# A change to a kernel

A Trainium2 kernel in Tile. Each change is traced through the code before it is run; then its result is given, and at the end why.

## The inputs

From the reference program:

~~~python
D_MODEL = 2048
BATCH = 1
SEQ = 256
DEPTH = 2
HEAD_DIM = 128
GRID_W = 64
NA_HEADS = 8
NA_WIDTH = NA_HEADS * HEAD_DIM
NA_WIN_R = 8
NA_WIN_C = 16
WA_HEADS = 8
WA_KV_HEADS = 2
WA_WIDTH = WA_HEADS * HEAD_DIM
WA_KV_WIDTH = WA_KV_HEADS * HEAD_DIM
WA_WINDOW = 128
WA_BLOCK = 128
MIX_WIDTH = NA_WIDTH + WA_WIDTH
PROJ_SPLITS = (NA_WIDTH, NA_WIDTH, NA_WIDTH, WA_WIDTH, WA_KV_WIDTH, WA_KV_WIDTH)
PROJ_WIDTH = sum(PROJ_SPLITS)
D_FF = 5632
CONV_W = 3
ROPE_THETA = 10000.0
EPS = 1e-6
NEG = -1e30
kernel_name = "hybrid_na_swa_convffn_encoder"
_drawn_inputs = setup_inputs
def setup_inputs(seed: int = 0) -> dict:
    key = jax.random.key(seed)
    ks = jax.random.split(key, 20)
    f32 = jnp.float32
    nrm = lambda k, shp, sc: jax.random.normal(k, shp, f32) * sc
    centre = jnp.zeros((CONV_W, 1), f32).at[CONV_W // 2].set(1.0)
    return {
        "x": nrm(ks[0], (BATCH, SEQ, D_MODEL), 1.0),
        "positions": jnp.arange(SEQ, dtype=jnp.int32),
        "ln1_g": 1.0 + nrm(ks[1], (DEPTH, D_MODEL), 0.02),
        "w_in": nrm(ks[2], (DEPTH, D_MODEL, PROJ_WIDTH), D_MODEL ** -0.5),
        "qn_a": 1.0 + nrm(ks[3], (DEPTH, HEAD_DIM), 0.02),
        "kn_a": 1.0 + nrm(ks[4], (DEPTH, HEAD_DIM), 0.02),
        "rpb": nrm(ks[5], (DEPTH, NA_HEADS, 2 * NA_WIN_R - 1, 2 * NA_WIN_C - 1), 0.1),
        "qn_b": 1.0 + nrm(ks[6], (DEPTH, HEAD_DIM), 0.02),
        "kn_b": 1.0 + nrm(ks[7], (DEPTH, HEAD_DIM), 0.02),
        "sink": nrm(ks[8], (DEPTH, WA_HEADS), 0.5),
        "on_a": 1.0 + nrm(ks[9], (DEPTH, NA_WIDTH), 0.02),
        "on_b": 1.0 + nrm(ks[10], (DEPTH, WA_WIDTH), 0.02),
        "w_out": nrm(ks[11], (DEPTH, MIX_WIDTH, D_MODEL), 0.5 * MIX_WIDTH ** -0.5),
        "ln2_g": 1.0 + nrm(ks[12], (DEPTH, D_MODEL), 0.02),
        "w_up": nrm(ks[13], (DEPTH, D_MODEL, 2 * D_FF), D_MODEL ** -0.5),
        "conv_w": centre[None] + nrm(ks[14], (DEPTH, CONV_W, 2 * D_FF), 0.3),
        "conv_b": nrm(ks[15], (DEPTH, 2 * D_FF), 0.01),
        "w_down": nrm(ks[16], (DEPTH, D_FF, D_MODEL), 0.5 * D_FF ** -0.5),
    }
def setup_inputs(seed=0):
    import zlib
    import numpy as np
    out = dict(_drawn_inputs(seed))
    spreads = {}
    factors = {'ln1_g': 2.709,
     'qn_a': 8.0,
     'kn_a': 8.0,
     'qn_b': 7.474,
     'kn_b': 7.626,
     'sink': 8.0,
     'on_a': 5.636,
     'on_b': 5.418,
     'ln2_g': 4.459,
     'conv_b': 8.0}
    for name, (base, spread) in spreads.items():
        noise = np.random.default_rng([zlib.crc32(name.encode()), seed]).standard_normal(out[name].shape)
        drawn = base * np.exp(spread * noise) if base else spread * noise
        out[name] = __import__('jax').numpy.asarray(drawn.astype(out[name].dtype))
    for name, factor in factors.items():
        out[name] = (out[name] * factor).astype(out[name].dtype)
    return out
~~~

## The kernel

This version passes the check below.

~~~python
import math
from contextlib import ExitStack
import numpy as np
import concourse.bass as bass
import concourse.tile as tile
from concourse import mybir
from concourse._compat import with_exitstack
from concourse.masks import make_identity
F32 = mybir.dt.float32
F32R = mybir.dt.float32r
I32 = mybir.dt.int32
AF = mybir.ActivationFunctionType
ALU = mybir.AluOpType
AX = mybir.AxisListType
P = 128
L = 2
T = 256
TT = T // P
D = 2048
KD = D // P
HD = 128
NH = 8
GRID_W = 64
WIN_R = 8
WIN_C = 16
WINDOW = 128
FF = 5632
NF = FF // P
FG = 4
CHUNKS = (8, 8, 8, 8, 12)
MIDS = 17
NB = 4
EPS = 1e-6
NEG = -1e30
JOBS = ("va0", "kvb", "qb0", "qb1", "ka0", "qa0", "qa1", "ka1", "va1")
NJ = len(JOBS)
KW = T // 2 + WIN_C // 2 * (T // GRID_W)
SCALE = 1.0 / math.sqrt(HD)
LOAD_AHEAD = 3
SPLIT_AHEAD = 4
AHEAD_PRIO = 40
SHIFT = 48
UP_AT = 56
WARM = 14
SPARE = 3 * (("qT", 3),) + 2 * (("kT", 2),) + (("kTb", 1), ("v_a", 1))
@with_exitstack
def encoder_kernel(
    ctx: ExitStack,
    tc: tile.TileContext,
    a: dict,
    out: bass.AP,
):
    nc = tc.nc
    const = ctx.enter_context(tc.tile_pool(name="const", bufs=1))
    wp = ctx.enter_context(tc.tile_pool(name="wp", bufs=2))
    act = ctx.enter_context(tc.tile_pool(name="act", bufs=1))
    work = ctx.enter_context(tc.tile_pool(name="work", bufs=2))
    psum = ctx.enter_context(tc.tile_pool(name="psum", bufs=4, space=bass.MemoryType.PSUM))
    def load_const(name, shape, src, dt=F32):
        t = const.tile(shape, dt, name=name)
        nc.sync.dma_start(out=t, in_=src)
        return t
    x = const.tile([P, TT, D], F32, name="x")
    const.tile([P, SHIFT], F32, name="shift")
    head = const.tile([P, 2 * L * KD + 2 * T], F32, name="head")
    ln_g = head[:, 0:2 * L * KD].rearrange("p (w l k) -> p w l k", w=2, l=L)
    ident = const.tile([P, P], F32, name="ident")
    make_identity(nc, ident)
    ones = const.tile([P, P], F32, name="ones")
    nc.vector.memset(ones, 1.0)
    power = const.tile([P, TT * 4], F32, name="power")
    nc.vector.memset(power, -0.5)
    halfpi = const.tile([P, 1], F32, name="halfpi")
    nc.vector.memset(halfpi, math.pi / 2)
    def mm(ps, lhsT, rhs, start, stop):
        nc.tensor.matmul(ps, lhsT, rhs, start=start, stop=stop, skip_group_check=True)
    def rsqrt(ps, inv_n, dst, tag):
        v = work.tile(list(dst.shape), F32, name="v_" + tag, bufs=1)
        nc.vector.tensor_scalar(v, ps, inv_n, EPS, op0=ALU.mult, op1=ALU.add)
        e = power[:, 0:math.prod(dst.shape[1:])]
        if len(dst.shape) == 3:
            e = e.rearrange("p (t h) -> p t h", t=TT)
        nc.gpsimd.tensor_tensor(dst, v, e, op=ALU.pow)
    def split(hi, lo, src, scale=None):
        if scale is None:
            high = nc.scalar.activation(hi, src, AF.Copy)
            nc.vector.tensor_sub(lo, src, hi.bitcast(F32))
        else:
            high = nc.scalar.activation(hi, src, AF.Copy, scale=scale)
            nc.vector.scalar_tensor_tensor(lo, src, scale, hi.bitcast(F32),
                                           op0=ALU.mult, op1=ALU.subtract)
        return high
    def add_square(acc, src, first):
        sq = acc if first else work.tile([P, T], F32, name="sq", bufs=2)
        nc.scalar.activation(sq, src, AF.Square)
        if not first:
            nc.gpsimd.tensor_add(acc, acc, sq)
    xs = {}
    st = {}
    def prep_x(l, which, k, src):
        xs[k] = act.tile([P, 2, T], F32R, name=f"xs{k}")
        split(xs[k][:, 0], xs[k][:, 1], src, ln_g[:, which, l, k:k + 1])
    def square_x(nb):
        if nb == 0:
            st["ss"] = act.tile([P, TT, NB + 24], F32, name="ss_x")[:, :, 0:NB]
        for tt in range(TT):
            sq = work.tile([P, TT, T], F32, name="prob", bufs=2)
            nc.scalar.activation(sq.rearrange("p t n -> p (t n)"), x[:, tt, nb * 512:(nb + 1) * 512], AF.Square,
                                 accum_out=st["ss"][:, tt, nb:nb + 1])
    def turn_x(l, which, nb):
        for k in range(4 * nb, 4 * nb + 4, 2):
            ps = psum.tile([P, 2, T], F32, name="S", bufs=2)
            for j in range(2):
                for tt in range(TT):
                    nc.tensor.transpose(ps[:, j, tt * P:(tt + 1) * P], x[:, tt, (k + j) * P:(k + j + 1) * P], ident)
            for j in range(2):
                prep_x(l, which, k + j, ps[:, j, :])
    def stat_x(which):
        v = work.tile([P, TT], F32, name="ssum", bufs=2)
        nc.vector.reduce_sum(v, st["ss"], axis=AX.X)
        st["r1"] = act.tile([P, TT], F32, name="r1")
        rsqrt(v, 1.0 / D, st["r1"], "c2")
        if which == 1:
            d = work.tile([P, 4, HD], F32, name="tq", bufs=2)
            for tt in range(TT):
                nc.vector.tensor_scalar(d[:, tt], ident, st["r1"][:, tt:tt + 1], None, op0=ALU.mult)
            ps = psum.tile([P, T], F32, name="pv", bufs=1)
            mm(ps, ones, d[:, 0:TT].rearrange("p t d -> p (t d)"), True, True)
            st["r2"] = act.tile([P, T], F32, name="acc_b")
            nc.scalar.activation(st["r2"], ps, AF.Copy)
    def stat_o(grp):
        ps = psum.tile([P, TT], F32, name="pv", bufs=1)
        for tt in range(TT):
            mm(ps[:, tt:tt + 1], acc_o[grp][:, tt * P:(tt + 1) * P], ones[:, 0:1], True, True)
        st["ro"] = act.tile([P, TT], F32, name="ro", bufs=2)
        rsqrt(ps, 1.0 / (NH * HD), st["ro"], "c2")
    rope = {}
    def rope_base():
        W = [P, TT, HD // 2]
        posf = const.tile([P, TT], F32, name="posf")
        nc.vector.tensor_copy(posf, par["pos"])
        tmp = work.tile([P, 4, HD], F32, name="tq", bufs=2)
        r, k1, k2, r1 = (tmp[:, i].rearrange("p (t d) -> p t d", t=TT) for i in range(4))
        for tt in range(TT):
            nc.vector.tensor_scalar(r[:, tt], par["inv"], posf[:, tt:tt + 1], None, op0=ALU.mult)
        pieces = []
        rest = 2 * math.pi
        from fractions import Fraction
        rest = Fraction(0x6487ED5110B4611A62633145C06E, 1 << 108)
        for _ in range(8):
            m, e = math.frexp(float(rest))
            piece = math.floor(m * 128) * 2.0 ** (e - 7)
            pieces.append(piece)
            rest -= Fraction(piece)
        i2p = 1.0 / (2 * math.pi)
        def nearest(dst, src, unit):
            magic = 1.5 * 2.0 ** 23 * unit
            nc.vector.tensor_scalar(dst, src, i2p, magic, op0=ALU.mult, op1=ALU.add)
            nc.vector.tensor_scalar(dst, dst, magic, None, op0=ALU.subtract)
        def less(dst, k, c):
            nc.vector.scalar_tensor_tensor(dst, k, -c, dst, op0=ALU.mult, op1=ALU.add)
        yield
        nearest(k1, r, 4096.0)
        nc.vector.tensor_copy(r1, r)
        for c in pieces[:5]:
            less(r1, k1, c)
        yield
        nearest(k2, r1, 1.0)
        for c in pieces:
            less(r, k1, c)
            less(r, k2, c)
            yield
        nearest(k1, r, 1.0)
        yield
        for c in pieces[:5]:
            less(r, k1, c)
        nc.vector.tensor_scalar(r, r, 3.1415925, -3.1415925, op0=ALU.min, op1=ALU.max)
        sin = const.tile(W, F32, name="sin")
        cos = const.tile(W, F32, name="cos")
        nc.scalar.activation(k2, r, AF.Abs)
        nc.scalar.activation(sin, r, AF.Sin)
        nc.scalar.activation(cos, k2, AF.Sin, scale=-1.0, bias=halfpi)
        rope["sin"], rope["cos"] = sin, cos
    def load_qk_g(l):
        par["qk_g"] = act.tile([P, 4, HD], F32, name="qk_g")
        nc.sync.dma_start(out=par["qk_g"], in_=a["qk_g"][l].partition_broadcast(P))
    def rope_tables(l):
        h = HD // 2
        for n, w, s in (("q", 2, SCALE), ("k", 3, 1.0)):
            ta = act.tile([P, TT, HD], F32, name=f"ta_{n}")
            tb = act.tile([P, TT, HD], F32, name=f"tb_{n}")
            for tt in range(TT):
                g1, g2 = par["qk_g"][:, w, 0:h], par["qk_g"][:, w, h:HD]
                for dst, tr, g, sg in ((ta[:, tt, 0:h], "cos", g1, s), (ta[:, tt, h:HD], "cos", g2, s),
                                       (tb[:, tt, 0:h], "sin", g2, -s), (tb[:, tt, h:HD], "sin", g1, s)):
                    nc.vector.scalar_tensor_tensor(dst, rope[tr][:, tt], sg, g, op0=ALU.mult, op1=ALU.mult)
            rope[n] = ta, tb
        gq = act.tile([P, HD], F32, name="gq")
        nc.vector.tensor_scalar(gq, par["qk_g"][:, 0], SCALE, None, op0=ALU.mult)
        rope["ga"] = gq, par["qk_g"][:, 1]
    qT, kT, V, acc_o = {}, {}, {}, {}
    os = {}
    def evac_v(ps, cols, key):
        n = len(range(*cols.indices(512)))
        if key[0] == "b":
            V[key] = act.tile([P, 2, TT, n], F32R, name="v_b", bufs=1)
            for tt in range(TT):
                split(V[key][:, 0, tt], V[key][:, 1, tt], ps[:, tt, cols], st["r1"][:, tt:tt + 1])
            return
        v = act.tile([P, TT, n], F32, name="v_a", bufs=1)
        for tt in range(TT):
            nc.scalar.activation(v[:, tt, :], ps[:, tt, cols], AF.Copy, scale=st["r1"][:, tt:tt + 1])
        V[key] = v
    def evac_qk(ps, nh, kind):
        n = nh * HD
        grp, isq = kind[1], kind[0] == "q"
        qn = []
        ss = work.tile([P, TT, 4], F32, name="ss", bufs=2)
        for tt in range(TT):
            q = work.tile([P, 4, HD], F32, name="qtok", bufs=3)[:, :nh, :]
            nc.scalar.activation(q, ps[:, tt, :n].rearrange("p (h d) -> p h d", h=nh), AF.Copy,
                                 scale=st["r1"][:, tt:tt + 1])
            sq = work.tile([P, 4, HD], F32, name="tq", bufs=2)[:, :nh, :]
            nc.scalar.activation(sq, q, AF.Square)
            nc.vector.reduce_sum(ss[:, tt, :nh], sq, axis=AX.X)
            qn.append(q)
        if nh < 4:
            ssv = work.tile([P, TT, nh], F32, name="ssk", bufs=1)
            nc.vector.tensor_copy(ssv, ss[:, :, :nh])
            ss = ssv
        r = work.tile([P, TT, nh], F32, name=f"r_qk{nh}", bufs=2)
        rsqrt(ss, 1.0 / HD, r, f"qk{nh}")
        for tt in range(TT):
            q = qn[tt]
            nc.vector.tensor_mul(q, q, r[:, tt, :, None].to_broadcast([P, nh, HD]))
            if grp == "a":
                g = rope["ga"][0 if isq else 1]
                nc.vector.tensor_mul(q, q, g[:, None, :].to_broadcast([P, nh, HD]))
            else:
                ta, tb = rope["q" if isq else "k"]
                h = HD // 2
                t = work.tile([P, 4, HD], F32, name="tq", bufs=2)[:, :nh, :]
                nc.vector.tensor_mul(t[:, :, 0:h], q[:, :, h:HD], tb[:, tt, None, 0:h].to_broadcast([P, nh, h]))
                nc.vector.tensor_mul(t[:, :, h:HD], q[:, :, 0:h], tb[:, tt, None, h:HD].to_broadcast([P, nh, h]))
                nc.vector.tensor_mul(q, q, ta[:, tt, None, :].to_broadcast([P, nh, HD]))
                nc.vector.tensor_add(q, q, t)
        return qn
    def transpose_qk(qn, nh, store, base, bufs, tag, two_parts):
        for p in range(0, nh, 2):
            ps = psum.tile([P, 2, T], F32, name="tr", bufs=1)
            for j in range(2):
                for tt in range(TT):
                    nc.tensor.transpose(ps[:, j, tt * P:(tt + 1) * P], qn[tt][:, p + j, :], ident)
            if two_parts:
                t = [act.tile([P, 2, T], F32R, name=n, bufs=k) for n, k in ((tag, bufs), ("mid", MIDS))]
                split(*t, ps)
                for j in range(2):
                    store[base + p + j] = [w[:, j, :] for w in t]
            else:
                t = act.tile([P, 2, T], F32, name=tag, bufs=bufs)
                nc.scalar.activation(t, ps, AF.Copy)
                for j in range(2):
                    store[base + p + j] = t[:, j, :]
    sm = {}
    def load_bias(l, h):
        b = work.tile([P, TT, KW], F32, name="bias", bufs=2)
        nc.sync.dma_start(out=b, in_=a["bias"][l, h])
        sm["bias", h] = b
    def thrice(ps, w, mv, first, last):
        for i, (p, m) in enumerate(((0, 0), (1, 0), (0, 1))):
            mm(ps, w[p], mv[m], first and i == 0, last and i == 2)
    def scores(l, grp, h):
        q = qT[grp, h]
        k = kT[grp, h if grp == "a" else h // 4]
        ps = psum.tile([P, TT, T], F32, name="S", bufs=2)
        if grp == "a":
            p = prob_a[h % len(prob_a)]
            b = sm.pop(("bias", h))
            keys = [slice(tt * (T - KW), tt * (T - KW) + KW) for tt in range(TT)]
            init = 3e38
        else:
            p = work.tile([P, TT, T], F32, name="prob", bufs=2)
            b = par["mask_b"]
            keys = [slice(0, T)] * TT
            init = par["nsink"][:, l * NH + h:l * NH + h + 1]
        n = keys[0].stop
        for tt in range(TT):
            if grp == "a":
                mm(ps[:, tt, 0:n], q[:, tt * P:(tt + 1) * P], k[:, keys[tt]], True, True)
            else:
                thrice(ps[:, tt], [w[:, tt * P:(tt + 1) * P] for w in q], k, True, True)
        nm = work.tile([P, TT], F32, name="nm", bufs=3)
        rs = work.tile([P, TT], F32, name="rs", bufs=3)
        for tt in range(TT):
            nc.vector.tensor_tensor_reduce(p[:, tt, keys[tt]], ps[:, tt, 0:n], b[:, tt, :], -1.0, init,
                                           ALU.add, ALU.min, nm[:, tt:tt + 1])
        for tt in range(TT):
            nc.scalar.activation(p[:, tt, keys[tt]], p[:, tt, keys[tt]], AF.Exp, scale=-1.0,
                                 bias=nm[:, tt:tt + 1], accum_out=rs[:, tt:tt + 1])
        if grp == "b":
            es = work.tile([P, TT], F32, name="es", bufs=2)
            nc.scalar.activation(es, nm, AF.Exp, bias=par["sink"][:, l * NH + h:l * NH + h + 1])
            nc.vector.tensor_add(rs, rs, es)
        nc.vector.reciprocal(rs, rs)
        for tt in range(TT):
            nc.vector.tensor_scalar(p[:, tt, keys[tt]], p[:, tt, keys[tt]], rs[:, tt:tt + 1], None, op0=ALU.mult)
        sm[grp, h] = p
    def transpose_p(grp, h):
        p = sm.pop((grp, h))
        ps = psum.tile([P, TT, T], F32, name="tr", bufs=1)
        for kt in range(TT):
            for tt in range(TT):
                nc.tensor.transpose(ps[:, kt, tt * P:(tt + 1) * P], p[:, tt, kt * P:(kt + 1) * P], ident)
        if grp == "a":
            t = work.tile([P, TT, T], F32, name="pT", bufs=4)
            e = T - KW
            for kt in range(TT):
                nc.scalar.activation(t[:, kt, 0:KW], ps[:, kt, kt * e:kt * e + KW], AF.Copy)
        else:
            t = [work.tile([P, TT, T], F32R, name="pT", bufs=4) for _ in range(2)]
            split(*t, ps)
        sm["T", grp, h] = t
    def values(l, grp, h):
        t = sm.pop(("T", grp, h))
        ps = psum.tile([P, T], F32, name="pv", bufs=1)
        if grp == "a":
            v, c = V["a", h // 4], (h % 4) * HD
            mm(ps[:, 0:KW], v[:, 0, c:c + HD], t[:, 0, 0:KW], True, False)
            mm(ps[:, T - KW:T], v[:, 1, c:c + HD], t[:, 1, 0:KW], False, True)
        else:
            v, c = V["b", 0], (h // 4) * HD
            for kt in range(TT):
                thrice(ps, [v[:, i, kt, c:c + HD] for i in range(2)], [w[:, kt, :] for w in t], kt == 0, kt == TT - 1)
        g = 0 if grp == "a" else 1
        if h == 0:
            acc_o[grp] = act.tile([P, T], F32, name=f"acc_{grp}")
        k = g * NH + h
        os[k] = act.tile([P, 2, T], F32R, name="mid", bufs=MIDS)
        split(os[k][:, 0], os[k][:, 1], ps, par["on_g"][:, l, g, h:h + 1])
        add_square(acc_o[grp], ps, h == 0)
    quanta = []
    side = {}
    def at(q, f, *args, half=1):
        side.setdefault((q, half), []).append((f, args))
    def two(ps, w_h, w_l, mv, first, last):
        mm(ps, w_h, mv, first, False)
        mm(ps[:, 1], w_l, mv[:, 0], False, last)
    def three(ps, terms, hv, lv, first, last, apart=False):
        n = len(terms)
        order = [(x_part, w, tt) for x_part, w in ((0, hv), (1, hv), (0, lv)) for tt in range(TT)]
        if apart:
            order.sort(key=lambda o: o[2])
        for x_part, w, tt in order:
            for i, x2 in enumerate(terms):
                mm(ps[:, tt], x2[:, x_part, tt * P:(tt + 1) * P], w[:, i],
                   first and w is hv and x_part == 0 and i == 0, last and w is lv and i == n - 1)
    cur = {}
    def banks(key, first):
        if first:
            cur[key] = psum.tile([P, TT, 512], F32, name="mm", bufs=2)
        return cur[key]
    def q_win(l, j, u):
        def body(q, half, hi, lo):
            ps = banks("in", u == 0 and half == 0)
            hv, lv = (w.rearrange("p (k n) -> p k n", k=2) for w in (hi, lo))
            k = 4 * u + 2 * half
            three(ps, (xs[k], xs[k + 1]), hv, lv, k == 0, k == KD - 2)
            if half == 0:
                return
            if u == 0 and j == 0 and l > 0:
                load_qk_g(l)
            if u == 2 and j == 1:
                rope_tables(l)
            if u == 3:
                if l == 0 and j == 0:
                    at(q + 4, done_win, q, l, j, ps, half=0)
                else:
                    done_win(q, l, j, ps)
        return body
    def done_win(q, l, j, ps):
        name = JOBS[j]
        if name == "kvb":
            evac_v(ps, slice(256, 512), ("b", 0))
            qn = evac_qk(ps, 2, "kb")
            at(q + 5, transpose_qk, qn, 2, _Keyed(kT, "b"), 0, 1, "kTb", True)
        elif name[0] == "v":
            g = int(name[2])
            evac_v(ps, slice(0, 512), ("a", g))
        else:
            g = int(name[2])
            grp = name[1]
            qn = evac_qk(ps, 4, name[:2])
            at(q + 3, transpose_qk, qn, 4, _Keyed(qT if name[0] == "q" else kT, grp), 4 * g,
               3 if name[0] == "q" else 2, name[0] + "T", grp == "b")
            if name in ("qb0", "qb1", "qa0", "ka1"):
                for i in range(4):
                    h = 4 * g + i
                    s = q + 4 + i
                    if grp == "a":
                        at(s - 3, load_bias, l, h)
                    at(s, scores, l, grp, h, half=0)
                    at(s + 2, transpose_p, grp, h)
                    at(s + (4 if grp == "a" else 3), values, l, grp, h)
    def add_x(nb, ps, r=None):
        xv = x[:, :, nb * 512:(nb + 1) * 512]
        if r is None and not isinstance(ps, _Both):
            nc.vector.tensor_add(xv, xv, ps)
        elif r is None:
            for tt in range(TT):
                nc.vector.tensor_add(xv[:, tt], xv[:, tt], ps[:, tt])
        else:
            for tt in range(TT):
                nc.vector.scalar_tensor_tensor(xv[:, tt], ps[:, tt], r[:, tt:tt + 1], xv[:, tt],
                                               op0=ALU.mult, op1=ALU.add)
    def q_wout(l, grp, nb, u):
        def body(q, half, hi, lo):
            g = 0 if grp == "a" else 1
            ps = banks("out", u == 0 and half == 0)
            hv, lv = (w.rearrange("p (k n) -> p k n", k=2) for w in (hi, lo))
            h = 4 * u + 2 * half
            three(ps, (os[g * NH + h], os[g * NH + h + 1]), hv, lv, h == 0, h == NH - 2)
            if nb == 0 and u == 0 and half == 1:
                stat_o(grp)
            if u == 1 and half == 1:
                if grp == "b":
                    add_x(nb, ps, st["ro"])
                else:
                    whole_x(q, l, 1, nb, ps, st["ro"])
        return body
    def whole_x(q, l, which, nb, ps, r=None, after=(1, 0)):
        with tc.high_priority(offset=4 * AHEAD_PRIO if nb == NB - 1 else 0):
            add_x(nb, ps, r)
        at(q + after[0], square_x, nb, half=after[1])
        at(q + after[0], turn_x, l, which, nb, half=after[1])
        if nb == NB - 1:
            at(q + 1, stat_x, which)
    gs = {}
    count = {}
    def middle(l, f):
        name, bufs = "mid", MIDS
        if f >= NF - CHUNKS[-1]:
            k = count[l] = count.get(l, 0) + 1
            if k > MIDS:
                name, bufs = SPARE[k - MIDS - 1]
        if name == "v_a":
            return act.tile([P, 2, 2, T], F32R, name=name, bufs=bufs)[:, 0]
        return act.tile([P, 2, T], F32R, name=name, bufs=bufs)
    def q_up(l, f, u):
        def body(q, half, hi, lo):
            if u == 0 and half == 0:
                cur["up"] = psum.tile([P, 2, 2, T], F32, name="mm", bufs=2)
            ps = cur["up"]
            hv, lv = (w.rearrange("p (k j n) -> p k j n", k=4, j=2) for w in (hi, lo))
            for j in range(2):
                for kk in range(4):
                    k = 8 * u + 4 * half + kk
                    two(ps[:, j], hv[:, kk, j], lv[:, kk, j], xs[k], k == 0, k == KD - 1)
            if u == 1 and half == 1:
                glu(l, f, ps)
        return body
    def glu(l, f, ps):
        ux = halo[f % 2]
        r = T // GRID_W
        t = work.tile([P, 2, T], F32, name="prob", bufs=2)
        nc.scalar.activation(t, ps[:, :, 0], AF.Copy)
        nc.vector.tensor_add(t, t, ps[:, :, 1])
        nc.vector.tensor_mul(ux[:, :, r:r + T], t, st["r2"][:, None, :].to_broadcast([P, 2, T]))
        nc.gpsimd.tensor_copy(ux[:, :, 1:r], ux[:, :, T:T + r - 1])
        nc.gpsimd.tensor_copy(ux[:, :, T + r:T + 2 * r - 1], ux[:, :, r + 1:2 * r])
        y = work.tile([P, 2, T], F32, name="pT", bufs=4)
        for j in range(2):
            c = j * NF + f
            w0, w1, w2, b = (par["conv"][:, l, i, c:c + 1] for i in range(4))
            nc.scalar.activation(y[:, j, :], ux[:, j, r:r + T], AF.Identity, scale=w1, bias=b)
            for w, o in ((w0, 0), (w2, 2 * r)):
                nc.vector.scalar_tensor_tensor(y[:, j, :], ux[:, j, o:o + T], w, y[:, j, :],
                                               op0=ALU.mult, op1=ALU.add)
        nc.scalar.activation(t[:, 0, :], y[:, 0, :], AF.Silu)
        m = work.tile([P, T], F32, name="bias", bufs=2)
        nc.vector.tensor_mul(m, t[:, 0, :], y[:, 1, :])
        gs[f] = middle(l, f)
        split(gs[f][:, 0], gs[f][:, 1], m)
        ms[f] = m
        if f % 2:
            sums_mid(l, f // 2, ms.pop(f - 1), ms.pop(f))
    ms, ss = {}, {}
    def sums_mid(l, p, m1, m2):
        a, b = slice(0, P), slice(P, T)
        v = work.tile([P, 4, HD], F32, name="tq", bufs=2)
        nc.vector.tensor_add(v[:, 0], m1[:, b], m2[:, b])
        nc.vector.tensor_sub(v[:, 1], v[:, 0], m1[:, a])
        nc.vector.tensor_sub(v[:, 2], m1[:, a], m1[:, b])
        nc.vector.tensor_sub(v[:, 3], m2[:, a], v[:, 1])
        for i in range(2):
            t = middle(l, 2 * p)
            split(t[:, 0], t[:, 1], v[:, 2 * i:2 * i + 2].rearrange("p j n -> p (j n)"))
            for j in range(2):
                ss[p, 2 * i + j] = t[:, :, j * P:(j + 1) * P]
    def q_seven(l, c, i):
        f = sum(CHUNKS[:c]) + 2 * i
        p = f // 2
        n_pairs = CHUNKS[c] // 2
        a, b = slice(0, P), slice(P, T)
        def body(q, part, hi, lo):
            if i == 0 and part == 0:
                t = psum.tile([P, 2, 512], F32, name="mm", bufs=2)
                ps = {1: t[:, 0], 6: t[:, 1]}
                for n, name, k in ((5, "S", 2), (7, "S", 2), (3, "tr", 1), (4, "pv", 1)):
                    ps[n] = psum.tile([P, 512], F32, name=name, bufs=k)
                cur["seven"] = ps
            ps = cur["seven"]
            hv, lv = (w.rearrange("p (k n) -> p k n", k=2) for w in (hi, lo))
            todo = (((3, ss[p, 3]), (1, gs[f][:, :, a])),
                    ((7, ss[p, 2]), (5, ss[p, 0])),
                    ((4, gs[f + 1][:, :, b]), (6, ss[p, 1])))[part]
            for j, (n, x2) in enumerate(todo):
                for x_part, w in ((0, hv), (1, hv), (0, lv)):
                    mm(ps[n], x2[:, x_part], w[:, j], i == 0 and x_part == 0 and w is hv,
                       i == n_pairs - 1 and w is lv)
            if i == n_pairs - 1 and part == 2:
                with tc.high_priority(offset=AHEAD_PRIO):
                    add_seven(ps)
                if c == len(CHUNKS) - 1:
                    for nb in range(2):
                        leave_x(q, l, nb, (2, nb))
        return body
    def add_seven(ps):
        t = work.tile([P, 4, HD], F32, name="tq", bufs=2).rearrange("p a d -> p (a d)")
        x11, x12 = x[:, 0, 0:512], x[:, 0, 512:1024]
        x21, x_2, x2_ = x[:, 1, 0:512], x[:, :, 512:1024], x[:, 1, 0:1024].rearrange("p (j n) -> p j n", j=2)
        both = lambda v: v[:, None, :].to_broadcast([P, 2, 512])
        nc.vector.tensor_add(x11, x11, ps[1])
        nc.scalar.activation(t, ps[1], AF.Copy)
        nc.vector.tensor_add(t, t, ps[6])
        nc.vector.tensor_add(x12, x12, t)
        nc.vector.tensor_add(x12, x12, ps[3])
        nc.vector.tensor_add(x_2, x_2, both(ps[5]))
        nc.vector.tensor_add(t, t, ps[7])
        nc.vector.tensor_add(x2_, x2_, both(t))
        nc.vector.tensor_sub(x21, x21, ps[4])
    def leave_x(q, l, nb, after):
        if l + 1 < L:
            at(q + after[0], square_x, nb, half=after[1])
            at(q + after[0], turn_x, l + 1, 0, nb, half=after[1])
            if nb == NB - 1:
                at(q + after[0], stat_x, 0)
        else:
            m = slice(nb * 512, (nb + 1) * 512)
            for tt in range(TT):
                nc.sync.dma_start(out=out[:, tt, m], in_=x[:, tt, m])
    def q_plain(l, c, n=2):
        f0 = sum(CHUNKS[:c]) + (8 if n == 1 else 0)
        def body(q, half, hi, lo):
            if half == 0:
                cur["dn"] = psum.tile([P, TT, 512], F32, name="mm", bufs=2)
            ps = cur["dn"][:, 0]
            hv, lv = (w.rearrange("p (k n) -> p k n", k=2) for w in (hi, lo))
            for x_part, w in ((0, hv), (1, hv), (0, lv)):
                for i in range(2):
                    mm(ps, gs[f0 + 4 * half + 2 * i + 1][:, x_part, 0:P], w[:, i],
                       half == 0 and i == 0 and x_part == 0 and w is hv, half == n - 1 and i == 1 and w is lv)
            if half == n - 1:
                xv = x[:, 0, 0:512]
                nc.vector.tensor_add(xv, xv, ps)
        return body
    def q_down(l, c, nb, g):
        f0, nf = sum(CHUNKS[:c]), CHUNKS[c]
        def body(q, half, hi, lo):
            ps = cur["dn"]
            hv, lv = (w.rearrange("p (k n) -> p k n", k=2) for w in (hi, lo))
            i = FG * g + 2 * half
            last = l == L - 1 and c == len(CHUNKS) - 1 and nb == NB - 1
            cut = nf - FG if last else 0
            if last and i >= cut:
                if i == cut:
                    add_x(nb, ps)
                    cur["end"] = [psum.tile([P, 512], F32, name="S", bufs=2) for _ in range(TT)]
                ps = _Both(*cur["end"])
            three(ps, (gs[f0 + i], gs[f0 + i + 1]), hv, lv, i in (0, cut), i in (cut - 2, nf - 2),
                  last and i == nf - 2)
            if i < nf - 2:
                return
            if last:
                for tt in range(TT):
                    xv = x[:, tt, nb * 512:(nb + 1) * 512]
                    nc.vector.tensor_add(xv, xv, ps[:, tt])
                    for j in range(2):
                        m = slice(nb * 512 + j * 256, nb * 512 + (j + 1) * 256)
                        (nc.sync, nc.scalar)[j].dma_start(out=out[:, tt, m], in_=x[:, tt, m])
                return
            with tc.high_priority(offset=4 * AHEAD_PRIO if c == len(CHUNKS) - 1 and nb == NB - 1 else 0):
                add_x(nb, ps)
            if c == len(CHUNKS) - 1:
                leave_x(q, l, nb, (8, 0) if nb == 2 else (1, 1))
        return body
    for l in range(L):
        for j in range(NJ):
            for u in range(4):
                quanta.append((a["w_in"][l, j, u], q_win(l, j, u), ""))
        for grp in "ba":
            for nb in range(NB):
                for u in range(2):
                    quanta.append((a["w_out"][l, 0 if grp == "a" else 1, nb, u], q_wout(l, grp, nb, u), ""))
        f = 0
        for c, nf in enumerate(CHUNKS):
            end = min(sum(CHUNKS[:c + 1]) + 1, NF)
            while f < end:
                for u in range(2):
                    quanta.append((a["w_up"][l, f, u], q_up(l, f, u), "up"))
                f += 1
            down = lambda nb, g: (a["w_down"][l, sum(CHUNKS[:c]) // FG + g, nb], q_down(l, c, nb, g), "")
            seven = lambda i: (a["w_seven"][l, sum(CHUNKS[:c]) // 2 + i], q_seven(l, c, i), "seven")
            quanta.append((a["w_plain"][l, c], q_plain(l, c), ""))
            if nf == 8:
                for i in range(4):
                    quanta += [seven(i), down(2 + i // 2, i % 2)]
            else:
                quanta += [seven(0), down(2, 0), seven(1), down(2, 1), seven(2), down(2, 2)]
                quanta.append((a["w_plain"][l, c + 1], q_plain(l, c, 1), "half"))
                quanta += [seven(3), down(3, 0), seven(4), seven(5), down(3, 1), down(3, 2)]
    halves = {"seven": 3, "half": 1}
    steps = [(q, h) for q in range(len(quanta)) for h in range(halves.get(quanta[q][2], 2))]
    raw, hl, left, loads, highs = {}, {}, {}, {}, {}
    def load(q, parts=1):
        if q < len(quanta):
            raw[q] = wp.tile([P, 2048], F32, name="raw", bufs=3)
            left[q] = halves.get(quanta[q][2], 2)
            m = (1024 if quanta[q][2] == "half" else 2048) // parts
            for j in range(parts):
                loads[q] = nc.sync.dma_start(out=raw[q][:, j * m:(j + 1) * m], in_=quanta[q][0][:, j * m:(j + 1) * m])
    def split_seven(w, part, hi, lo):
        hv, lv = (t.rearrange("p (k n) -> p k n", k=2) for t in (hi, lo))
        if part == 1:
            nc.vector.tensor_sub(w[:, 1:3], w[:, 1:3], w[:, 2:4])
            nc.vector.tensor_add(w[:, 3], w[:, 3], w[:, 1])
            nc.vector.tensor_sub(w[:, 0], w[:, 3], w[:, 0])
        return split(hv, lv, (w[:, 1::2], w[:, 1:3], w[:, 0::3])[part])
    def split_w(s, parts=1):
        if s < len(steps):
            q, half = steps[s]
            kind = quanta[q][2]
            o = UP_AT if kind == "up" else 0
            hl[s] = tuple(wp.tile([P, 1024 + 64], F32R, name=t, bufs=SPLIT_AHEAD + 1)[:, o:o + 1024]
                          for t in ("whi", "wlo"))
            with tc.high_priority(offset=AHEAD_PRIO if s >= KD // 2 else 0):
                if kind == "seven":
                    highs[s] = split_seven(raw[q].rearrange("p (k n) -> p k n", k=4), half, *hl[s])
                else:
                    m = 1024 // parts
                    for j in range(parts):
                        highs[s] = split(*(t[:, j * m:(j + 1) * m] for t in hl[s]),
                                         raw[q][:, half * 1024 + j * m:half * 1024 + (j + 1) * m])
            left[q] -= 1
            if left[q] == 0:
                del raw[q]
                load(q + LOAD_AHEAD)
    xT = []
    nc.scalar.dma_start(out=head, in_=a["head"])
    for i in range(KD // 2):
        if i == 0:
            xT.append(head[:, 2 * L * KD:].rearrange("p (j t) -> p j t", j=2))
            continue
        xT.append(act.tile([P, 2, T], F32, name="mid", bufs=MIDS))
        if i < 3:
            nc.scalar.dma_start(out=xT[i], in_=a["xT"][:, 2 * i:2 * i + 2, :])
        if i == 1:
            nc.scalar.activation(const.tile([P, 1], F32, name="junk"), halfpi, AF.Copy)
    def first_x(i):
        for j in range(2):
            prep_x(0, 0, 2 * i + j, xT[i][:, j, :])
    load(0, 4)
    load(1)
    for i in range(3, KD // 2):
        nc.sync.dma_start(out=xT[i], in_=a["xT"][:, 2 * i:2 * i + 2, :])
        if i == 5:
            load(2)
    par = {}
    def load_x(nb):
        n = slice(nb * 512, (nb + 1) * 512)
        with tc.issue_after(loads[LOAD_AHEAD + nb].ins):
            nc.sync.dma_start(out=x[:, :, n], in_=a["x"][:, :, n])
    def square_first(nb):
        with tc.issue_after(highs[2 * (LOAD_AHEAD + nb) + 1].ins):
            square_x(nb)
    def load_rest():
        with tc.issue_after(loads[LOAD_AHEAD + NB].ins):
            load_small()
    def load_small():
        par["mask_b"] = xT[0]
        nc.sync.dma_start(out=par["mask_b"], in_=a["mask_b"])
        for n, shape, src in (
                ("sink", [P, L * NH], a["sink"].partition_broadcast(P)),
                ("on_g", [P, L, 2, NH], a["on_g"]),
                ("conv", [P, L, 4, 2 * NF], a["conv"])):
            par[n] = load_const(n, shape, src)
        par["nsink"] = const.tile([P, L * NH], F32, name="nsink")
        nc.vector.tensor_scalar(par["nsink"], par["sink"], -1.0, None, op0=ALU.mult)
    prob_a = []
    halo = []
    for i in range(2):
        halo.append(const.tile([P, 2, T + 2 * T // GRID_W], F32, name=f"halo{i}"))
        nc.gpsimd.memset(halo[i], 0.0)
    for i in range(3):
        prob_a.append(const.tile([P, TT, T], F32, name=f"prob_a{i}"))
        nc.gpsimd.memset(prob_a[i], 0.0)
    ps = psum.tile([P, T], F32, name="pv", bufs=1)
    for i in range(WARM):
        mm(ps[:, 0:P], ones, ones, True, True)
    for i in range(SPLIT_AHEAD):
        first_x(i)
        split_w(i, 2 if i == 0 else 1)
    for n, shape, dt, src in (
            ("pos", [P, TT], I32, a["pos"]),
            ("inv", [P, HD // 2], F32, a["inv"].partition_broadcast(P))):
        par[n] = load_const(n, shape, src, dt)
    load_qk_g(0)
    for nb in range(NB):
        at(1 + nb, load_x, nb, half=0)
        at(3 + nb, square_first, nb, half=0)
    at(7, stat_x, 0, half=0)
    at(5, load_rest)
    turn = rope_base()
    for i in range(12):
        at(4 + i // 6, next, turn, None, half=(i // 3) % 2)
    for s, (q, half) in enumerate(steps):
        if s + SPLIT_AHEAD < KD // 2:
            first_x(s + SPLIT_AHEAD)
        split_w(s + SPLIT_AHEAD)
        quanta[q][1](q, half, *hl.pop(s))
        for f, args in side.pop((q, half), []):
            f(*args)
class _Both:
    def __init__(self, *tiles):
        self.tiles = tiles
    def __getitem__(self, i):
        return self.tiles[i[1]][i[0]]
class _Keyed:
    def __init__(self, d, k):
        self.d, self.k = d, k
    def __setitem__(self, i, v):
        self.d[self.k, i] = v
def _layout(inputs):
    f = {k: np.asarray(v) for k, v in inputs.items()}
    c = np.ascontiguousarray
    o = {}
    rows = T // GRID_W
    down = np.arange(T).reshape(rows, GRID_W).T.reshape(-1)
    o["x"] = c(f["x"][0][down].reshape(TT, P, D).transpose(1, 0, 2))
    o["xT"] = c(f["x"][0][down].T.reshape(KD, P, T).transpose(1, 0, 2))
    o["pos"] = c(f["positions"][down].reshape(TT, P).T)
    d = HD
    inv = np.float32(10000.0) ** (-np.arange(0, d, 2, dtype=np.float32) / np.float32(d))
    o["inv"] = inv.astype(np.float32)
    ln_g = np.stack([f["ln1_g"], f["ln2_g"]]).reshape(2, L, KD, P).transpose(3, 0, 1, 2)
    o["head"] = c(np.concatenate([ln_g.reshape(P, -1), o["xT"][:, :2].reshape(P, -1)], 1))
    o["qk_g"] = c(np.stack([f["qn_a"], f["kn_a"], f["qn_b"], f["kn_b"]], 1))
    o["sink"] = c(f["sink"].reshape(-1))
    o["on_g"] = c(np.stack([f["on_a"], f["on_b"]], 1).reshape(L, 2, NH, P).transpose(3, 0, 1, 2))
    conv = np.concatenate([f["conv_w"], f["conv_b"][:, None]], 1)
    o["conv"] = c(conv.reshape(L, 4, 2 * NF, P).transpose(3, 0, 1, 2))
    w = f["w_in"]
    qa, ka, va, qb = (w[:, :, i * 1024:(i + 1) * 1024] for i in range(4))
    kvb = w[:, :, 4096:]
    h = slice(0, 512), slice(512, 1024)
    js = {"kvb": kvb, "qb0": qb[..., h[0]], "qb1": qb[..., h[1]], "va0": va[..., h[0]], "va1": va[..., h[1]],
          "ka0": ka[..., h[0]], "ka1": ka[..., h[1]], "qa0": qa[..., h[0]], "qa1": qa[..., h[1]]}
    wi = np.stack([js[j] for j in JOBS], 1)
    o["w_in"] = c(wi.reshape(L, NJ, 4, 4, P, 512).transpose(0, 1, 2, 4, 3, 5)).reshape(L, NJ, 4, P, 2048)
    o["w_out"] = c(f["w_out"].reshape(L, 2, 2, 4, P, NB, 512).transpose(0, 1, 5, 2, 4, 3, 6)).reshape(
        L, 2, NB, 2, P, 2048)
    o["w_up"] = c(f["w_up"].reshape(L, 2, 8, P, 2, NF, P).transpose(0, 5, 1, 3, 2, 4, 6)).reshape(
        L, NF, 2, P, 2048)
    wd = f["w_down"]
    four = wd[:, :, :1024].reshape(L, NF // 2, 2, P, 2, 512)
    o["w_seven"] = c(np.stack([four[:, :, k, :, m] for k, m in ((1, 0), (1, 1), (0, 1), (0, 0))], 3)).reshape(
        L, NF // 2, P, 2048)
    pairs = np.minimum(np.arange((NF // 2 + 3) // 4 * 4), NF // 2 - 1)
    o["w_plain"] = c(four[:, :, 1, :, 0][:, pairs].reshape(L, -1, 4, P, 512).transpose(0, 1, 3, 2, 4)).reshape(L, -1, P, 2048)
    o["w_down"] = c(f["w_down"].reshape(L, NF // FG, FG, P, NB, 512).transpose(0, 1, 4, 3, 2, 5)).reshape(
        L, NF // FG, NB, P, 2048)
    r, cc = np.arange(T) // GRID_W, np.arange(T) % GRID_W
    wr = min(WIN_R, rows)
    r0 = np.clip(r - wr // 2, 0, rows - wr)
    c0 = np.clip(cc - WIN_C // 2, 0, GRID_W - WIN_C)
    inside = ((cc[None] >= c0[:, None]) & (cc[None] < c0[:, None] + WIN_C)
              & (r[None] >= r0[:, None]) & (r[None] < r0[:, None] + wr))
    dr = np.clip(r[None] - r[:, None], -(WIN_R - 1), WIN_R - 1) + WIN_R - 1
    dc = np.clip(cc[None] - cc[:, None], -(WIN_C - 1), WIN_C - 1) + WIN_C - 1
    bias = np.full((L, NH, T, T), NEG, np.float32)
    bias[:, :, inside] = f["rpb"][:, :, dr[inside], dc[inside]]
    bias = bias[:, :, down][:, :, :, down]
    bias = np.stack([bias[:, :, tt * P:(tt + 1) * P, tt * (T - KW):tt * (T - KW) + KW] for tt in range(TT)], 2)
    o["bias"] = c(bias.transpose(0, 1, 3, 2, 4))
    i = np.arange(T)
    mb = np.where(np.abs(i[:, None] - i[None]) <= WINDOW, np.float32(0), np.float32(NEG))
    mb = mb[down][:, down]
    o["mask_b"] = c(mb.reshape(TT, P, T).transpose(1, 0, 2).astype(np.float32))
    return o
def kernel(**inputs):
    import concourse.bacc as _bacc
    from concourse.bass_utils import run_bass_kernel_spmd as _run
    nc = _bacc.Bacc("TRN2", target_bir_lowering=False, num_devices=1,
                     dynamic_dma_scratch_size=1024)
    arrays, args = {}, {}
    for name, arr in _layout(inputs).items():
        arrays[f"in_{name}"] = arr
        args[name] = nc.dram_tensor(f"in_{name}", arr.shape, mybir.dt.from_np(arr.dtype),
                                    kind="ExternalInput").ap()
    out = nc.dram_tensor("out_0", (P, TT, D), F32, kind="ExternalOutput").ap()
    with tile.TileContext(nc, schedule_with_timeline_sim=True) as tc:
        encoder_kernel(tc, args, out)
    r = _run(nc, [arrays], core_ids=[0])
    y = r.results[0]["out_0"].transpose(1, 0, 2).reshape(GRID_W, T // GRID_W, D)
    return np.ascontiguousarray(y.transpose(1, 0, 2).reshape(T, D))[None]
~~~

## The check

Each version is built for the chip and then run in the instruction-level simulator with its race detector on. The run must end, and the outputs must be finite and agree with the reference within bounds. A version can fail by a data race, a semaphore race, a deadlock, NaN or inf, wrong values, a read of memory that it has not written, or a refusal by the build. The simulator fills memory that was never written with NaN and refuses most reads of bytes that still belong to an earlier tile. Tile gives a tile its slot at its first write; tiles of one tag take their slots in the order in which the code first writes them, while other ready work may be reordered; a deadlock over slots is found when the kernel is built.

## Change 1, to the kernel above

~~~diff
--- before.py
+++ after.py
@@ -28,6 +28,8 @@
 NF = FF // P
 FG = 4
 CHUNKS = (8, 8, 8, 8, 12)
+PART = 8
+PAIRS = PART // 2
 MIDS = 17
 NB = 4
 EPS = 1e-6
@@ -42,7 +44,7 @@
 SHIFT = 48
 UP_AT = 56
 WARM = 14
-SPARE = 3 * (("qT", 3),) + 2 * (("kT", 2),) + (("kTb", 1), ("v_a", 1))
+SPARE = 3 * (("qT", 3),)
 @with_exitstack
 def encoder_kernel(
     ctx: ExitStack,
@@ -442,8 +444,6 @@
             k = count[l] = count.get(l, 0) + 1
             if k > MIDS:
                 name, bufs = SPARE[k - MIDS - 1]
-        if name == "v_a":
-            return act.tile([P, 2, 2, T], F32R, name=name, bufs=bufs)[:, 0]
         return act.tile([P, 2, T], F32R, name=name, bufs=bufs)
     def q_up(l, f, u):
         def body(q, half, hi, lo):
@@ -481,7 +481,7 @@
         gs[f] = middle(l, f)
         split(gs[f][:, 0], gs[f][:, 1], m)
         ms[f] = m
-        if f % 2:
+        if f % 2 and f < NF - CHUNKS[-1] + PART:
             sums_mid(l, f // 2, ms.pop(f - 1), ms.pop(f))
     ms, ss = {}, {}
     def sums_mid(l, p, m1, m2):
@@ -499,7 +499,6 @@
     def q_seven(l, c, i):
         f = sum(CHUNKS[:c]) + 2 * i
         p = f // 2
-        n_pairs = CHUNKS[c] // 2
         a, b = slice(0, P), slice(P, T)
         def body(q, part, hi, lo):
             if i == 0 and part == 0:
@@ -516,13 +515,10 @@
             for j, (n, x2) in enumerate(todo):
                 for x_part, w in ((0, hv), (1, hv), (0, lv)):
                     mm(ps[n], x2[:, x_part], w[:, j], i == 0 and x_part == 0 and w is hv,
-                       i == n_pairs - 1 and w is lv)
-            if i == n_pairs - 1 and part == 2:
+                       i == PAIRS - 1 and w is lv)
+            if i == PAIRS - 1 and part == 2:
                 with tc.high_priority(offset=AHEAD_PRIO):
                     add_seven(ps)
-                if c == len(CHUNKS) - 1:
-                    for nb in range(2):
-                        leave_x(q, l, nb, (2, nb))
         return body
     def add_seven(ps):
         t = work.tile([P, 4, HD], F32, name="tq", bufs=2).rearrange("p a d -> p (a d)")
@@ -548,8 +544,8 @@
             m = slice(nb * 512, (nb + 1) * 512)
             for tt in range(TT):
                 nc.sync.dma_start(out=out[:, tt, m], in_=x[:, tt, m])
-    def q_plain(l, c, n=2):
-        f0 = sum(CHUNKS[:c]) + (8 if n == 1 else 0)
+    def q_plain(l, c):
+        f0 = sum(CHUNKS[:c])
         def body(q, half, hi, lo):
             if half == 0:
                 cur["dn"] = psum.tile([P, TT, 512], F32, name="mm", bufs=2)
@@ -558,19 +554,25 @@
             for x_part, w in ((0, hv), (1, hv), (0, lv)):
                 for i in range(2):
                     mm(ps, gs[f0 + 4 * half + 2 * i + 1][:, x_part, 0:P], w[:, i],
-                       half == 0 and i == 0 and x_part == 0 and w is hv, half == n - 1 and i == 1 and w is lv)
-            if half == n - 1:
+                       half == 0 and i == 0 and x_part == 0 and w is hv, half == 1 and i == 1 and w is lv)
+            if half == 1:
                 xv = x[:, 0, 0:512]
                 nc.vector.tensor_add(xv, xv, ps)
         return body
     def q_down(l, c, nb, g):
         f0, nf = sum(CHUNKS[:c]), CHUNKS[c]
         def body(q, half, hi, lo):
-            ps = cur["dn"]
+            if nb >= 2:
+                ps = cur["dn"]
+            elif half == 0:
+                ps = cur["dn", nb] = (psum.tile([P, TT, 512], F32, name="mm", bufs=2) if nb == 0 else
+                                      _Both(*(psum.tile([P, 512], F32, name=n, bufs=1) for n in ("tr", "pv"))))
+            else:
+                ps = cur["dn", nb]
             hv, lv = (w.rearrange("p (k n) -> p k n", k=2) for w in (hi, lo))
             i = FG * g + 2 * half
             last = l == L - 1 and c == len(CHUNKS) - 1 and nb == NB - 1
-            cut = nf - FG if last else 0
+            cut = nf - FG if last or nb < 2 else 0
             if last and i >= cut:
                 if i == cut:
                     add_x(nb, ps)
@@ -591,7 +593,7 @@
             with tc.high_priority(offset=4 * AHEAD_PRIO if c == len(CHUNKS) - 1 and nb == NB - 1 else 0):
                 add_x(nb, ps)
             if c == len(CHUNKS) - 1:
-                leave_x(q, l, nb, (8, 0) if nb == 2 else (1, 1))
+                leave_x(q, l, nb, ((2, 0), (1, 1), (5, 0), (1, 1))[nb])
         return body
     for l in range(L):
         for j in range(NJ):
@@ -609,23 +611,21 @@
                     quanta.append((a["w_up"][l, f, u], q_up(l, f, u), "up"))
                 f += 1
             down = lambda nb, g: (a["w_down"][l, sum(CHUNKS[:c]) // FG + g, nb], q_down(l, c, nb, g), "")
-            seven = lambda i: (a["w_seven"][l, sum(CHUNKS[:c]) // 2 + i], q_seven(l, c, i), "seven")
+            seven = lambda i: (a["w_seven"][l, c, i], q_seven(l, c, i), "seven")
             quanta.append((a["w_plain"][l, c], q_plain(l, c), ""))
             if nf == 8:
                 for i in range(4):
                     quanta += [seven(i), down(2 + i // 2, i % 2)]
             else:
-                quanta += [seven(0), down(2, 0), seven(1), down(2, 1), seven(2), down(2, 2)]
-                quanta.append((a["w_plain"][l, c + 1], q_plain(l, c, 1), "half"))
-                quanta += [seven(3), down(3, 0), seven(4), seven(5), down(3, 1), down(3, 2)]
-    halves = {"seven": 3, "half": 1}
-    steps = [(q, h) for q in range(len(quanta)) for h in range(halves.get(quanta[q][2], 2))]
+                quanta += [seven(0), down(2, 0), seven(1), down(2, 1), seven(2), down(2, 2), seven(3)]
+                quanta += [down(3, 0), down(0, 2), down(1, 2), down(3, 1), down(3, 2)]
+    steps = [(q, h) for q in range(len(quanta)) for h in range(3 if quanta[q][2] == "seven" else 2)]
     raw, hl, left, loads, highs = {}, {}, {}, {}, {}
     def load(q, parts=1):
         if q < len(quanta):
             raw[q] = wp.tile([P, 2048], F32, name="raw", bufs=3)
-            left[q] = halves.get(quanta[q][2], 2)
-            m = (1024 if quanta[q][2] == "half" else 2048) // parts
+            left[q] = 3 if quanta[q][2] == "seven" else 2
+            m = 2048 // parts
             for j in range(parts):
                 loads[q] = nc.sync.dma_start(out=raw[q][:, j * m:(j + 1) * m], in_=quanta[q][0][:, j * m:(j + 1) * m])
     def split_seven(w, part, hi, lo):
@@ -771,11 +771,11 @@
     o["w_up"] = c(f["w_up"].reshape(L, 2, 8, P, 2, NF, P).transpose(0, 5, 1, 3, 2, 4, 6)).reshape(
         L, NF, 2, P, 2048)
     wd = f["w_down"]
-    four = wd[:, :, :1024].reshape(L, NF // 2, 2, P, 2, 512)
-    o["w_seven"] = c(np.stack([four[:, :, k, :, m] for k, m in ((1, 0), (1, 1), (0, 1), (0, 0))], 3)).reshape(
-        L, NF // 2, P, 2048)
-    pairs = np.minimum(np.arange((NF // 2 + 3) // 4 * 4), NF // 2 - 1)
-    o["w_plain"] = c(four[:, :, 1, :, 0][:, pairs].reshape(L, -1, 4, P, 512).transpose(0, 1, 3, 2, 4)).reshape(L, -1, P, 2048)
+    n = NF // PART
+    four = wd[:, :n * PART * P, :1024].reshape(L, n, PART // 2, 2, P, 2, 512)
+    o["w_seven"] = c(np.stack([four[:, :, :, k, :, m] for k, m in ((1, 0), (1, 1), (0, 1), (0, 0))], 4)).reshape(
+        L, n, PART // 2, P, 2048)
+    o["w_plain"] = c(four[:, :, :, 1, :, 0].transpose(0, 1, 3, 2, 4)).reshape(L, n, P, 2048)
     o["w_down"] = c(f["w_down"].reshape(L, NF // FG, FG, P, NB, 512).transpose(0, 1, 4, 3, 2, 5)).reshape(
         L, NF // FG, NB, P, 2048)
     r, cc = np.arange(T) // GRID_W, np.arange(T) % GRID_W
~~~

### Trace

1. Hunks in order.
- `PART = 8`, `PAIRS = 4`: new constants.
- `SPARE` shrinks to three `("qT", 3)` entries; the `v_a` branch of `middle` goes. Tags mid, qT.
- `glu`: `sums_mid` only for f < 44 − 12 + 8 = 40. Touches `ss`, `count`.
- `q_seven`: stop flags and `add_seven` at i = 3; its `leave_x` for nb 0, 1 goes.
- `q_plain`: always two halves.
- `q_down`: nb 0 gets a new "mm" tile, nb 1 a `_Both` of "tr" and "pv"; `cut = 8` for nb < 2; new `leave_x` offsets.
- Quanta of the last chunk reordered, `down(0, 2)` and `down(1, 2)` added, kind "half" removed; `w_seven[l, c, i]`.
- `load`, `steps`: no "half".
- `_layout`: `w_seven` [L,5,4,P,2048], `w_plain` [L,5,P,2048].

2. Layout. n = 44 // 8 = 5; `wd[:, :5120, :1024]` reshapes to (L,5,4,2,P,2,512): 5·4·2·128 = 5120 rows, 2·512 columns. `four[:, :, :, k, :, m]` is (L,5,4,P,512); stacking at axis 4 gives (L,5,4,P,4,512), in the order `split_seven` reads. Chunk c starts at f0 = 8c for c = 0..4, so `w_seven[l, c, i]` holds rows f = 8c+2i, 8c+2i+1, matching `f = sum(CHUNKS[:c]) + 2 * i`. `w_plain[l, c]` is (P, pair, 512); half h, slot i is pair 2h+i, and the matmul uses `gs[f0 + 4*half + 2*i + 1]`, the odd member of that pair. Indices agree.

3. Is every f covered for every column block in chunk 4? Columns 0..1023: f 32..39 by seven(0..3) plus plain; f 40..43 by `down(0, 2)`, `down(1, 2)`, weights `w_down[l, 8 + 2, nb]`, rows f 40..43, index 10 < 11. Columns 1024..2047: down(2|3, g = 0,1,2) cover f 32..43. Pairs needed by seven: p = 16..19, made at f = 33, 35, 37, 39, all < 40. For f 40..43 `ms[f]` is never popped, which is only a Python reference. No term is missing or doubled.

4. Does `SPARE` run out? `count` rises for f ≥ 32: twelve `gs` tiles plus two per `sums_mid` for four pairs, 20 in all. (The old count was 12 + 12 = 24 = 17 + 7, which matches the old `SPARE`.) Order: f32 k1, f33 k2, sums k3-4, … f39 k14, sums k15-16, f40 k17, f41 k18, f42 k19, f43 k20. k 18..20 index `SPARE[0..2]`. The qT tiles are [P,2,T], 2 KiB, three slots, and their attention readers finished earlier in the layer. In layer 1 the qT tiles wait on `gs[41..43]` of layer 0, whose last reader is `down(3, 2)`, traced before them.

5. Do 17 mid slots suffice? f32 is traced before chunk 3's down quanta (`end` = 33): chunk 3 holds 8 gs + 8 sums + gs[32] = 17. Then f33..f40 take 16 tiles, k2..k17, in the slots chunk 3 frees in its seven and down quanta, traced earlier. Seventeen live at the peak, equal to `MIDS`.

6. Flags of the new downs. `down(0, 2)`: half 0 gives i = 8, `cut` = 8, `i in (0, cut)` true, so first; `i in (6, 10)` false; `i < nf - 2` returns. Half 1: i = 10, last flag set, `add_x(0, ps)` with one `tensor_add` of `x[:, :, 0:512]` and the [P,2,512] tile. `last` is false since nb ≠ 3, so the `cur["end"]` branch is skipped. In `three`, start fires at `w is hv, x_part == 0, i == 0` once per tt, and tt 0 and tt 1 are separate banks. The Trainium skill, "PSUM — Partial Sum Buffer", says a first matmul clears the written-bits of its whole bank; each bank here holds one group. `down(1, 2)`: `_Both.__getitem__` maps `ps[:, tt]` to `tiles[tt][:]`, tr for tt 0, pv for tt 1, each [P,512] fp32, one bank. `add_x` takes the `elif r is None` branch per tt. VectorE, one PSUM input each: legal.

7. PSUM slots: mm 2×2 banks, S 2×1, tr 1, pv 1; eight banks, tag sizes unchanged. Sequence of chunk 4:
- plain: `cur["dn"]` = mm slot A, live to down(3,2), restarted by first flags at down(2,0) and down(3,0), after the `tensor_add` reads.
- seven(0): mm slot B, both S, tr, pv; last readers in `add_seven` at seven(3) part 2.
- down(0,2): needs an mm slot; A is live, B frees after `add_seven`, which depends on seven matmuls ahead of it on PE. Can it be starved by A? No reader of B is traced later.
- down(1,2): tr and pv, freed by the reads of `ps[3]`, `ps[4]` in `add_seven`.
- next layer's first `banks("in")`: B, free after `add_x(0)`.
No cycle among these.

8. Side work in layer 0, with down(2,2) = Q, seven(3) = Q+1, down(3,0) Q+2, down(0,2) Q+3, down(1,2) Q+4, down(3,1) Q+5, down(3,2) Q+6.
- nb 2: `(5, 0)` → (Q+5, 0).
- nb 0: `(2, 0)` from Q+3 → (Q+5, 0), appended after nb 2.
- nb 1: `(1, 1)` → (Q+5, 1).
- nb 3: `(1, 1)` → (Q+7, 1), with `stat_x` last in that list.
All keys are later than the step that registers them, and halves 0, 1 exist. `turn_x` takes S tiles only after Q+1, when `ps[5]`, `ps[7]` have been read, so no S wait points forward. `xs[8..11]` are rewritten after the last `q_up` reader. First quantum of layer 1 (u = 0) needs xs0..3, written at Q+5; u = 3 needs xs12..15, written at Q+7.

9. `square_x` order at (Q+5, 0): nb 2 runs before nb 0. Only `if nb == 0:` creates `st["ss"]`. So `square_x(2)` writes `accum_out=st["ss"][:, tt, 2:3]` into the old tile, the one made in the `whole_x` phase of w_out. Next `square_x(0)` executes `st["ss"] = act.tile(..., name="ss_x")`, a new tile, and writes column 0. `square_x(1)` writes column 1, `square_x(3)` column 3. Is column 2 of the new tile written by anything? No line does. In the passing order, nb 0 fell at seven(5)+2 = down(3,2) half 0, and nb 2's `(8, 0)` from down(2,2) counted half, seven3, down(3,0), seven4, seven5, down(3,1), down(3,2), then the next layer's first quantum, so nb 0 came first. The change reverses that.

10. The read. `stat_x(0)` at (Q+7, 1): `reduce_sum(v, st["ss"], axis=AX.X)` reads [P,2,0:4] of the new tile. `act` has `bufs=1`, so the new tile takes the old slot once `square_x(2)`'s write has released it. Bytes 8..11 of each tt row were last written under the earlier tile. The simulator refuses most reads of bytes that still belong to an earlier tile, this one too; the value there would even be the right sum, but the read is refused regardless, on every schedule.

11. Layer 1 exits, briefly: `leave_x` stores `out[:, tt, m]` for nb 0, 1, 2 after their final `add_x`; nb 0's adds from plain and `add_seven` are traced earlier. `cur["end"]` takes two S tiles, free since seven(3). This lies after step 10 in any case.

12. Weighing. Build checks, slot counts and arithmetic close in steps 2 to 8. The one fault is step 10: at the boundary between layer 0 and layer 1, `stat_x` reads column 2 of an `ss_x` tile that never wrote it. It is fixed by trace order, not timing. The version is expected to stop there with a read of another tile's bytes.

Verdict before the run: it reads memory that it has not written, or goes out of bounds (chance of passing: 5 in 100).

### Result

The version read memory that it had not written, or went out of bounds.

~~~text
RuntimeError: Attempt to read data for sbuf tensor ss_x_9595 (id: 1529) accessed memory that's potentially conflicting with
  - ss_x_2785 (line 107, id: 507)
~~~

## Trying a fix

Steps 9 and 10 found this: the message's read of `ss_x_9595` is `stat_x` on the new tile, conflicting with `ss_x_2785`, likely step 9's earlier tile. A repair must run `square_x(0)` before `square_x(2)`; `(6, 0)` moves only block 2, still before `stat_x`.

~~~diff
--- before.py
+++ after.py
@@ -594,5 +594,5 @@
                 add_x(nb, ps)
             if c == len(CHUNKS) - 1:
-                leave_x(q, l, nb, ((2, 0), (1, 1), (5, 0), (1, 1))[nb])
+                leave_x(q, l, nb, ((2, 0), (1, 1), (6, 0), (1, 1))[nb])
         return body
     for l in range(L):
~~~

Blocks 0, 1, 2 and 3 now reach `square_x` at (Q+5, 0), (Q+5, 1), (Q+6, 0) and (Q+7, 1), so all four columns go into one tile before `stat_x`. `xs8` to `xs11` are still written before quantum u = 2 of layer 1, at Q+9. The S tiles stay free after `add_seven`. The remaining risk is a fault in layer 1 that the early stop hid; the indices and flags there close, so it weighs little. Chance of passing: 93 in 100.

The patched version passed the check.

The run confirms that the order of the blocks was the fault and that no second one lay behind it in the simulator; the patched version was not run on a chip. `(6, 0)` cures it by moving one block's work. The "must" of the try was too strict: creating the new tile ahead of all four `square_x` calls would also put every column under it, untested. It gives up one quantum of the lead that the change gave block 2's squares and transposes. Giving nb 0 the offset `(1, 1)`, hence (Q+4, 1), would also restore the order, untested.

## Why change 1 failed

The rule comes from the check: the simulator refuses most reads of bytes that still belong to an earlier tile, and the `reduce_sum` of `stat_x` is such a read. In the original kernel the order protected these lines: nb 0 fell at `down(3, 2)`, nb 2 one quantum later. Likely only the simulator's check objects, and a chip would read the right value (not run): block 2 of `x` was final, and the slot passes on only after that write.

The trace in hindsight. Step 9 decided it, and step 10 followed it to the refused read. Step 9's count for the passing order holds when recounted with down(2,2) as Q there (nb 0 at Q+7, nb 2 at Q+8), as do the counts in steps 4, 5 and 8. The patched version differs from the failing one only in the nb 2 offset, so its pass supports the slot, PSUM and coverage steps 2 to 8. Step 10's remark that the stale value is the right sum was not run.

To carry over. When a change reorders deferred `at(...)` work, recount each key and its order in the list, and check that the call creating a shared tile (`if nb == 0:`) is traced before every other writer of that tile's columns.
